# A change to a kernel

A Trainium2 kernel in raw Bass. Each change is traced through the code before it is run; then its result is given, and at the end why.

## The inputs

From the reference program:

~~~python
D_MODEL = 1024
BATCH = 1
SEQ = 256
DEPTH = 1
ATT_Q_HEADS = 8
ATT_KV_HEADS = 2
ATT_HEAD_DIM = 64
WINDOW = 128
ATT_BLOCK = 128
GLA_HEADS = 4
GLA_DK = 64
GLA_DV = 128
GLA_GATE_RANK = 16
GLA_GATE_NORMALIZER = 16.0
GLA_CHUNK = 64
N_EXPERTS = 32
TOP_K = 4
D_EXPERT = 1024
SWIGLU_LIMIT = 7.0
SWIGLU_ALPHA = 1.702
MOE_BLOCK = 128
NORM_EPS = 1e-6
ATT_WIDTH = ATT_Q_HEADS * ATT_HEAD_DIM
ATT_KV_WIDTH = ATT_KV_HEADS * ATT_HEAD_DIM
GLA_K_WIDTH = GLA_HEADS * GLA_DK
GLA_V_WIDTH = GLA_HEADS * GLA_DV
MIX_WIDTH = ATT_WIDTH + GLA_V_WIDTH
IN_SPLITS = (ATT_WIDTH, ATT_KV_WIDTH, ATT_KV_WIDTH, GLA_K_WIDTH, GLA_K_WIDTH, GLA_V_WIDTH, GLA_V_WIDTH, GLA_GATE_RANK)
IN_WIDTH = 2 * ATT_WIDTH + 2 * ATT_KV_WIDTH + 2 * GLA_K_WIDTH + 2 * GLA_V_WIDTH + GLA_GATE_RANK - ATT_WIDTH
HEAD_DIM = 64
D_MIX = D_MODEL
RG_WIDTH = 3 * D_MIX // 8
HG_WIDTH = 3 * D_MIX // 8
SC_WIDTH = D_MIX - RG_WIDTH - HG_WIDTH
RG_HEADS = RG_WIDTH // HEAD_DIM
HG_HEADS = HG_WIDTH // HEAD_DIM
def setup_inputs(seed=0):
    out = dict(first_inputs(seed))
    for name, value in second_inputs(seed + 1).items():
        if name != "x":
            out[name + "_2"] = value
    for name, value in third_inputs(seed + 2).items():
        if name != "x":
            out[name + "_3"] = value
    return out
def setup_inputs(seed=0):
    import zlib
    import numpy as np
    out = dict(_drawn_inputs(seed))
    spreads = {}
    factors = {'rg_b_r_2': 8.0, 'rg_b_i_2': 5.813}
    for name, (base, spread) in spreads.items():
        noise = np.random.default_rng([zlib.crc32(name.encode()), seed]).standard_normal(out[name].shape)
        drawn = base * np.exp(spread * noise) if base else spread * noise
        out[name] = __import__('jax').numpy.asarray(drawn.astype(out[name].dtype))
    for name, factor in factors.items():
        out[name] = (out[name] * factor).astype(out[name].dtype)
    return out
~~~

## The kernel

This version passes the check below. Parts that the changes do not touch are left out, as marked.

~~~python
from contextlib import ExitStack
import numpy as np
import concourse.bass as bass
from concourse import mybir
F32 = mybir.dt.float32
F32R = mybir.dt.float32r
I32 = mybir.dt.int32
ALU = mybir.AluOpType
ACT = mybir.ActivationFunctionType
AX = mybir.AxisListType
MUL, ADD, SUB, MAX, MIN = ALU.mult, ALU.add, ALU.subtract, ALU.max, ALU.min
T = 256
# ... lines 13 to 82 left out
class Mute:
# ... lines 84 to 87 left out
    copy_predicated = memset = dma_start = bn_stats = bn_aggr = If = nothing
# ... lines 89 to 95 left out
        self.sem, self.n, self.value, self.known, self.total = sem, 0, {}, None, 1
def flat(a):
    return a.rearrange("p a b -> p (a b)")
def two(a):
    return a.rearrange("p (a b) -> p a b", a=2)
# ... lines 101 to 104 left out
def over(ap, n):
    return ap.unsqueeze(1).to_broadcast([ap.shape[0], n, ap.shape[1]])
def along(ap, n):
    return ap.unsqueeze(2).to_broadcast([ap.shape[0], ap.shape[1], n])
class Plan:
    def __init__(self, nc, ctx, A, out):
        self.nc, self.ctx, self.A, self.out = nc, ctx, A, out
        self.counts, self.t, self.n_tiles = {}, {}, 0
        self.V, self.plist = {}, {}
# ... lines 114 to 117 left out
    def sb(self, name, shape, dt=F32, ctx=None):
        self.n_tiles += 1
        t = (ctx or self.ctx).enter_context(self.nc.sbuf_tensor(f"{name}_{self.n_tiles}", list(shape), dt))
        self.t[name] = t[tuple(slice(None) for _ in shape)]
        return self.t[name]
    def cc(self, name):
        tile, a, n = CONST_COLS[name]
        return self.t[tile][:, a:a + n]
# ... lines 126 to 130 left out
        self.drains, self.held, self.before, self.of = {}, {}, {}, {}
# ... lines 132 to 138 left out
    def up(self, name, *key, frees=None, by=1):
        sem = self.sem(name)
        c = self.counts[name]
        c.n += by
        if key:
            if key in c.value:
                raise ValueError(f"{name} {key} twice")
            c.value[key] = c.n
        if frees is not None:
            self.drains[frees] = (name, c.n)
        return sem, by
# ... lines 150 to 155 left out
    def total(self, name):
        return self.sem(name), self.counts[name].total
    def mark(self, name, *key):
        self.sem(name)
        self.counts[name].value[key] = self.counts[name].n
    def mm(self, *key):
        return self.at("mm_done", *key)
    def act(self, *key):
        return self.at("act_done", *key)
    def dve(self, *key):
        return self.at("dve_done", *key)
    def pool(self, *key):
        return self.at("pool_done", *key)
    def MM(self, *key):
        return self.up("mm_done", *key)
    def ACT(self, *key, frees=None):
        return self.up("act_done", *key, frees=frees)
    def DVE(self, *key, frees=None):
        return self.up("dve_done", *key, frees=frees)
    def POOL(self, *key):
        return self.up("pool_done", *key)
    def bank(self, e, *key, hold=False):
        b = self.rotation.pop(0)
        if not hold:
            self.rotation.append(b)
        old, self.held[b] = self.held.get(b), key
        self.of[key] = b
        if old is not None and self.known_drain is not None:
            name, value = self.known_drain[old]
            e.wait_ge(self.sem(name), value)
        return self.ps[b]
    def release(self, *key):
        self.rotation.append(self.of[key])
    def got(self, *key):
        return self.ps[self.of[key]]
    def unit(self, name, src, a, b):
# ... lines 192 to 194 left out
    def raw(self, name, src, a, b, flag, *key):
        self.raws[name] = (len(self.raws), len(self.loads), a, b)
        self.loads.append((src, a, b, flag, key))
# ... lines 198 to 200 left out
    def landed(self, j):
        return self.sem(f"landed{j % NSLOT}"), 16 * (j // NSLOT + 1)
    def raw_at(self, name):
        j = self.raws[name][1]
        return self.slot(j), self.landed(j)
    def border(self, name):
        self.raws[name] = (len(self.raws),)
    def past(self, engine, name):
        self.behind[engine] = self.raws[name][0] + 1
# ... lines 210 to 248 left out
def split_dve(k, e, upto):
    while k.may_split("dve", k.next_lo, upto):
        u = k.next_lo
        k.next_lo += 1
        e.wait_ge(*k.hi_at(u))
        e.tensor_tensor(k.half("lo", u), k.slot(k.units[u][0]), k.half("hi", u).bitcast(F32), SUB).then_inc(*k.up("lo_done"))
# ... lines 255 to 289 left out
def unit_mm(k, e, bank, u, xhi, xlo, tok=(), parts=None):
# ... lines 291 to 319 left out
    seen = set()
# ... lines 321 to 339 left out
    bank = k.bank(e, nm)
# ... lines 341 to 366 left out
        bank = k.bank(e, nm, c)
# ... lines 368 to 370 left out
def to_fm_act(k, e, nm, dst, ncol):
    for c in range(ncol):
        e.wait_ge(*k.mm(nm, c))
        e.activation(dst[:, c, :], k.got(nm, c)[:, 0:256], ACT.Copy).then_inc(*k.ACT(nm, c, frees=(nm, c)))
# ... lines 375 to 381 left out
def to_tok_act(k, e, nm, dst):
    for b in range(2):
        for i in range(2):
            e.wait_ge(*k.mm(nm, b, i))
            e.activation(dst[:, b, i * 512:(i + 1) * 512], k.got(nm, b, i)[:, :], ACT.Copy).then_inc(*k.ACT(nm, b, i, frees=(nm, b, i)))
def silu_dve(k, e, out, z, tmp, scale):
    e.scalar_tensor_tensor(tmp, tmp, 1.0, z, ADD, MUL).then_inc(*k.DVE())
    e.wait_ge(*k.dve())
    e.tensor_scalar(out, tmp, 0.5 * scale, None, MUL).then_inc(*k.DVE())
def conv_dve(k, e, out, src, taps, bias):
# ... lines 392 to 394 left out
    else:
        e.tensor_scalar(out, src, taps[-1], bias, MUL, ADD).then_inc(*k.DVE())
# ... lines 397 to 399 left out
def decay_pool(k, e, nm, S):
    e.memset(S.rearrange("p a b c -> p (a b c)"), 0.0).then_inc(*k.POOL(nm, "S"))
    for a in ("qe0", "qe1", "ke0", "ke1"):
        t = e.memset(k.t[nm + a], 0.0).then_inc(*k.POOL(nm, a))
# ... lines 404 to 408 left out
def decay_dve(k, e, nm, q, kk, g, n, S, tick=None):
    W = n * 256
    for r in (64, 128, 256):
        e.tensor_tensor_scan(k.t[f"{nm}P{r}"], k.cc(f"r{r}")[:, 0:W], flat(g), 0.0, MUL, ADD).then_inc(*k.DVE())
    e.wait_ge(*k.dve())
    for li in range(10):
        if 0 < li < 9:
# ... lines 416 to 421 left out
            e.tensor_tensor(E, P, P[:, :, h - 1:h].to_broadcast([128, nb, 2 * h]), SUB).then_inc(*k.DVE(nm, "E", li))
# ... lines 423 to 425 left out
            e.tensor_tensor(v(k.t[f"{nm}qe{i}"])[:, :, h:2 * h], v(flat(q))[:, :, h:2 * h], E[:, :, h:2 * h], MUL).then_inc(*k.DVE())
            e.tensor_tensor(v(k.t[f"{nm}ke{i}"])[:, :, 0:h], v(flat(kk))[:, :, 0:h], E[:, :, 0:h], MUL).then_inc(*k.DVE(nm, "level", li))
        if li > 0:
# ... lines 429 to 431 left out
            for c in range(n):
                for par in range(2):
# ... lines 434 to 438 left out
                    else:
                        mask = over(k.t["im"][:, pl, :], 2)
                        e.copy_predicated(S[:, 2 * c + par, 0:3:2, :], mask, two(bank[:, 0:256])).then_inc(*k.DVE(*key, frees=key))
def decay_act(k, e, nm, tick=None):
    for li in range(10):
        if 0 < li < 9:
# ... lines 445 to 448 left out
            e.activation(E, E, ACT.Exp, scale=-1.0).then_inc(*k.ACT(nm, "E", li))
# ... lines 450 to 489 left out
        bank = k.bank(e, nm, "s", job, h0)
# ... lines 491 to 493 left out
def score_dve(k, e, nm, job, i, nk, mask, scale, ntiles, prev, sink=None, gate=None):
# ... lines 495 to 499 left out
    for h0 in range(0, 4, per):
        hh = min(per, 4 - h0)
        e.wait_ge(*k.mm(nm, "s", job, h0))
        bank = k.got(nm, "s", job, h0)
        e.scalar_tensor_tensor(pv[:, h0:h0 + hh, :], bank[:, 0:hh * nk].rearrange("p (h k) -> p h k", h=hh), scale,
                               over(mask, hh), MUL, ADD).then_inc(*k.DVE(frees=(nm, "s", job, h0)))
# ... lines 506 to 508 left out
    if sink is not None:
        e.tensor_tensor(m[:, 0:4], m[:, 0:4], sink, MAX).then_inc(*k.DVE())
        e.wait_ge(*k.dve())
        e.tensor_tensor(m[:, 4:8], sink, m[:, 0:4], SUB).then_inc(*k.DVE(nm, "sink", job))
    e.tensor_tensor(pv, pv, along(m[:, 0:4], nk), SUB).then_inc(*k.DVE(nm, "less", job))
# ... lines 514 to 533 left out
def turn_pe(k, e, nm, job, i, nk, ntiles):
    pv = k.t[f"{nm}pt{i % ntiles}"][:, 0:4 * nk].rearrange("p (h k) -> p h k", h=4)
    e.wait_ge(*k.dve(nm, "p", job))
    for k0 in range(0, nk, 128):
        kn = min(128, nk - k0)
        bank = k.bank(e, nm, "turn", job, k0)
        for h in range(4):
            t = e.transpose(bank[0:kn, h * 128:(h + 1) * 128], pv[:, h, k0:k0 + kn], k.cc("ident"))
        t.then_inc(*k.MM(nm, "turn", job, k0))
    k.mark("mm_done", nm, "t", job)
def turn_act(k, e, nm, job, nk, outs, taken, owner):
    for k0 in range(0, nk, 128):
# ... lines 546 to 551 left out
        e.activation(outs[x % len(outs)][0:kn, :], k.got(nm, "turn", job, k0)[0:kn, :], ACT.Copy).then_inc(*k.ACT(nm, "turn", job, k0, frees=(nm, "turn", job, k0)))
def heads_out_act(k, e, nm, owner, o, gi, n):
    e.wait_ge(*k.mm(nm, "pv", owner))
    bv = k.got(nm, "pv", owner)[0:64, :].rearrange("p (c par t) -> p par c t", par=2, t=128)
    for par in range(2):
        e.activation(o[par * 64:par * 64 + 64, 2 * gi:2 * gi + 2, n * 128:(n + 1) * 128], bv[:, par], ACT.Copy).then_inc(*k.ACT(frees=(nm, "pv", owner)))
def add_x_dve(k, e, nm, x, n_groups, unit_of=None):
    for g in range(n_groups):
        u = k.first[nm] + g
        split_dve(k, e, u + 3)
        xc = flat(pair(x, g))
# ... lines 563 to 565 left out
    d = "abcd"[:len(A[n].shape)]
    return A[n].rearrange(" ".join(d) + " -> (" + " ".join(d) + ")")
def param_groups(A):
    one = [("c", DM), ("b_ada", 6 * DM)] + [(n, DM) for n in ("g_pre_mix", "g_post_mix", "g_pre_ffn", "g_post_ffn")] \
        + [("b_gla_gate", 256), ("g_gla_norm", 128)]
    second = [(n, int(np.prod(A[n].shape))) for n in (
        "norm_mix_gain_2", "rg_conv_w_2", "rg_conv_b_2", "rg_b_r_2", "rg_b_i_2", "rg_lambda_2",
# ... lines 573 to 578 stand in the diff
    rows, where = 0, []
    for name, n in names:
        where.append((name, n, rows))
        rows += (n + 127) // 128
    nt = (rows + 127) // 128
    PT = k.sb(f"PT{g}", [128, nt * 128], F32, ctx)
    PR = [k.sb(f"PR{g}_{i}", [128, 128], F32, early) for i in range(nt)]
    moves = []
    for name, n, r0 in where:
        ap = flat_param(k.A, name)
        k.V[name] = PT[:, r0:r0 + (n + 127) // 128]
# ... lines 590 to 600 left out
def params_load(k, e, g):
    e.wait_ge(*k.dve("params", "zero", g))
    for out, src in k.plist[g][2]:
        e.dma_start(out, src).then_inc(*k.up(f"params{g}", by=16))
# ... lines 605 to 608 left out
def params_pe(k, e, g):
    e.wait_ge(*k.total(f"params{g}"))
    for i, t in enumerate(k.plist[g][1]):
        e.transpose(k.bank(e, "params", g, i)[:, 0:128], t, k.cc("ident")).then_inc(*k.MM("params", g, i))
def params_dve(k, e, g):
# ... lines 614 to 617 left out
    k.mark("dve_done", "params", g)
def start_pe(k, e):
    e.wait_ge(*k.total("ident_in"))
    e.wait_ge(*k.dve("ones"))
    params_pe(k, e, 0)
def start_act(k, e):
    A, t, n = k.A, k.t, 128
    e.dma_start(t["const"][:, 0:n], A["const_f"][:, 0:n]).then_inc(*k.up("ident_in", by=16))
    params_load(k, e, 0)
    e.dma_start(t["tin"], A["x"][0].rearrange("(b p) n -> p b n", p=128)).then_inc(*k.up("x_in", by=16))
    for r in range(2):
        e.dma_start(t["b1"][r * NE:(r + 1) * NE, :], A["b_mlp1"][0]).then_inc(*k.up("b1_in", by=16))
    for out, src in ((t["sinks"], A["sinks"][0].partition_broadcast(128)), (t["br"], A["b_router"][0].partition_broadcast(128)),
                     (t["wup"], A["w_gla_gate_up"][0]), (t["wr"], wview(A["w_router"][0])), (t["b2"], A["b_mlp2"][0])):
        e.dma_start(out, src).then_inc(*k.up("small_in", by=16))
    e.dma_start(t["const"][:, n:], A["const_f"][:, n:]).then_inc(*k.up("const_in", by=16))
    e.dma_start(t["early"], A["const_e"]).then_inc(*k.up("const_in", by=16))
    masks = A["const_i"].rearrange("p (a b) -> p a b", a=9)
    e.dma_start(t["im"], masks[:, 0:8, :]).then_inc(*k.up("const_in", by=16))
    e.dma_start(t["causal"], masks[:, 8, :]).then_inc(*k.up("const_in", by=16))
# ... lines 638 to 640 left out
    e.activation(t["sc"], k.V["c"], ACT.Tanh, scale=0.5).then_inc(*k.ACT("c"))
def start_dve(k, e):
    t = k.t
    e.memset(t["ones"], 1.0 / DM).then_inc(*k.DVE())
    e.memset(t["one1"], 1.0).then_inc(*k.DVE())
    e.memset(t["o128"], 1.0 / 128).then_inc(*k.DVE("ones"))
# ... lines 647 to 651 left out
    silu_dve(k, e, t["sc"], k.V["c"], t["sc"], 1.0)
    k.mark("dve_done", "c")
# ... lines 654 to 661 left out
def ada_pe(k, e, i):
    u, landed = k.raw_at(("ada", i))
    bank = k.bank(e, "ada", i)
    e.wait_ge(*landed)
# ... lines 666 to 668 left out
def ada_act(k, e, i):
# ... lines 670 to 672 left out
    e.activation(k.t[f"row{i % 2}"][0:1, :], k.got("ada", i)[0:1, 0:256], ACT.Copy).then_inc(*k.ACT("ada", i, frees=("ada", i)))
# ... lines 674 to 689 left out
def first_pe(k, e):
# ... lines 691 to 696 left out
    e.wait_ge(*k.total("x_in"))
    to_fm_pe(k, e, "x", k.t["tin"], KC)
    flip_pe(k, e, 7)
    e.wait_ge(*k.total("b1_in"))
    bank = k.bank(e, "b1T")
# ... lines 702 to 713 left out
def first_dve(k, e):
    t = k.t
    e.wait_ge(*k.mm("b1T"))
    e.tensor_copy(flat(t["b1T"]), k.got("b1T")[:, :]).then_inc(*k.DVE(frees=("b1T",)))
    meet(k, e, DVE_, "first")
    k.past("dve", ("ada", 7))
def modulated_act(k, e, nm, x, shift):
    t = k.t
    rms_act(k, e, nm, x, t["sq"], t["rs"])
    for c in range(0, KC, 2):
        e.wait_ge(*k.dve(nm, "out", c))
        e.activation(t["xn"][:, c, :], t["xn"][:, c, :], ACT.Identity, bias=shift[:, c:c + 1]).then_inc(*k.ACT(nm, "shift", c))
def modulated_dve(k, e, nm, x, scale, shift):
# ... lines 727 to 729 left out
    for c in range(1, KC, 2):
        e.tensor_scalar(t["xn"][:, c, :], t["xn"][:, c, :], shift[:, c:c + 1], None, ADD).then_inc(*k.DVE(nm, "shift", c))
def pre1_pe(k, e):
# ... lines 733 to 735 left out
    e.wait_ge(*k.total("const_in"))
    e.wait_ge(*k.total("small_in"))
def pre1_act(k, e):
    e.wait_ge(*k.dve("mod", 0))
    modulated_act(k, e, "pre1", k.t["x"], k.t["mod"][:, 0:8])
    e.wait_ge(*k.total("const_in"))
    e.wait_ge(*k.total("small_in"))
def pre1_dve(k, e):
    t = k.t
    e.wait_ge(*k.mm("flip", 7))
    e.tensor_tensor(t["mod"][:, 0:16], k.mod_bank[:, 0:16], k.V["b_ada"][:, 0:16], ADD).then_inc(*k.DVE())
    e.wait_ge(*k.dve())
    e.scalar_tensor_tensor(t["s1"], t["mod"][:, 8:16], 1.0, k.V["g_pre_mix"], ADD, MUL).then_inc(*k.DVE("mod", 0))
# ... lines 749 to 752 left out
    e.wait_ge(*k.total("const_in"))
    e.wait_ge(*k.total("small_in"))
# ... lines 755 to 766 left out
def mixer_in_act(k, e):
    t = k.t
    for i in range(4):
        e.wait_ge(*k.dve("pre1", "shift", 2 * i + 1))
        e.wait_ge(*k.act("pre1", "shift", 2 * i))
        e.activation(pair(t["m_hi"], i), pair(t["xn"], i), ACT.Copy).then_inc(*k.ACT("m_parts", "hi", i))
    for g in range(10):
# ... lines 774 to 778 left out
        bank = k.got("w_in", g)[:, :]
        if g == 3:
            e.activation(flat(t["gq"]), bank, ACT.Copy, scale=0.125).then_inc(*k.ACT("w_in", g, frees=("w_in", g)))
        elif g == 4:
            e.activation(flat(t["gk"]), bank, ACT.Copy).then_inc(*k.ACT("w_in", g, frees=("w_in", g)))
        elif g in (5, 6):
# ... lines 785 to 799 left out
        bank = k.got("w_in", g)
# ... lines 801 to 812 left out
    bank = k.bank(e, "gla", "gate")
# ... lines 814 to 820 left out
        bank = k.bank(e, "gla", "out", h0)
# ... lines 822 to 883 left out
        bank = k.bank(e, "swa", "pv", job)
# ... lines 885 to 954 left out
    k.sb("causal", [128, 128], I32)
# ... lines 956 to 966 left out
    sb = lambda name, *sh: k.sb(name, sh, F32, ctx)
# ... lines 968 to 1022 left out
    bank = k.bank(e, "logits")
# ... lines 1024 to 1028 left out
    bank, tri, one = k.bank(e, "places"), k.cc("tri"), t["one1"]
# ... lines 1030 to 1045 left out
    bank = k.bank(e, "gT")
# ... lines 1047 to 1051 left out
    bank = k.bank(e, "perm")
# ... lines 1053 to 1057 left out
        for hf in range(2):
# ... lines 1059 to 1069 left out
        for hf in range(2):
# ... lines 1071 to 1097 left out
    bank = k.got("places")
# ... lines 1099 to 1106 left out
    both = slice(0, 2 * NE)
# ... lines 1108 to 1116 left out
    one = slice(0, NE)
# ... lines 1118 to 1136 left out
    bank = k.got("perm")[:, :].rearrange("p (i e) -> p i e", i=16)
# ... lines 1138 to 1157 left out
    bank = k.bank(e, "xg", n)
# ... lines 1159 to 1164 left out
    bank = k.bank(e, "G", n)
# ... lines 1166 to 1209 left out
        bank = k.got("up", n, j)
        e.tensor_scalar(t[f"sx{j}"], bank[:, 0:512:2], 7.0, None, MIN).then_inc(*k.DVE("gate", "x", n, j))
        e.tensor_scalar(a[:, j * 256:(j + 1) * 256], bank[:, 1:512:2], 7.0, -7.0, MIN, MAX).then_inc(*k.DVE(frees=("up", n, j)))
# ... lines 1213 to 1225 left out
    bank = k.bank(e, "aT", n)
# ... lines 1227 to 1325 left out
        for hf in range(2):
# ... lines 1327 to 1459 left out
        bank = k.bank(e, "moe_y", i)
# ... lines 1461 to 1555 left out
    e.activation(e1, e1, ACT.Exp, scale=-1.0).then_inc(*k.ACT("rg", "e1"))
# ... lines 1557 to 1570 left out
def rglru_dve(k, e):
    t, V, sm = k.t, k.V, k.t["rg_sm"]
# ... lines 1573 to 1628 left out
        bank = k.bank(e, "hg", "out", c)
# ... lines 1630 to 1637 left out
    e.activation(f, f, ACT.Exp, scale=-1.0).then_inc(*k.ACT("hg", "f"))
# ... lines 1639 to 1733 left out
def conv_ffn_act(k, e):
# ... lines 1735 to 1739 left out
    for i in range(NFF):
# ... lines 1741 to 1743 left out
        for half in range(2):
# ... lines 1745 to 1747 left out
            for j in range(2):
                ch = half * 22 + 2 * i + j
# ... lines 1750 to 1775 left out
def conv_ffn_dve(k, e):
# ... lines 1777 to 1779 left out
    for i in range(NFF):
        g, s = t[f"cv{i % 2}"], t[f"cs{i % 2}"]
        for half in range(2):
            split_dve(k, e, k.cf_up[i][half] + 3)
            for j in range(2):
                ch = half * 22 + 2 * i + j
# ... lines 1786 to 1834 left out
    A = k.A
    sb = lambda name, *sh: k.sb(name, sh, F32, ctx)
# ... lines 1837 to 1871 left out
        for i, bank in enumerate(banks):
# ... lines 1873 to 1879 left out
def norm_act(k, e, nm, ln):
    t, mv = k.t, k.t["moments"]
    gain, bias = k.V[ln + "_g_3"], k.V[ln + "_b_3"]
    def std(b):
# ... lines 1884 to 1888 left out
    for h in range(2):
        cols = slice(h * 512, (h + 1) * 512)
        e.activation(t["unit"][:, 0, cols], t["xa"][:, 0, cols], ACT.Identity, bias=mv[:, 0, 2:3], scale=mv[:, 0, 1:2]).then_inc(*k.ACT(nm, "unit", 0, h))
    std(1)
    for c in range(KC):
        if c % 2 == 0:
            e.wait_ge(*k.mm(nm, "turn", c // 2))
        e.activation(t["x_hi"][:, c, :], k.got(nm, "turn", c // 2)[:, c % 2 * 256:(c % 2 + 1) * 256], ACT.Identity,
                     bias=bias[:, c:c + 1], scale=gain[:, c:c + 1]).then_inc(*k.ACT(nm, "hi", c))
def sums_dve(k, e, nm, u, scale, b, h):
# ... lines 1899 to 1901 left out
    e.scalar_tensor_tensor(xa, k.got(nm, "acc", b, h)[:, :], scale, xa, MUL, ADD).then_inc(*k.DVE(frees=(nm, "acc", b, h)))
    e.wait_ge(*k.dve())
    e.bn_stats(t["stats"][:, b, h, :], xa).then_inc(*k.DVE())
def var_dve(k, e, nm, b):
    t, mv = k.t, k.t["moments"]
    e.wait_ge(*k.dve())
    e.bn_aggr(mv[:, b, 0:2], t["stats"][:, b, :, :].rearrange("p a b -> p (a b)")).then_inc(*k.DVE())
    e.wait_ge(*k.dve())
    e.tensor_scalar(mv[:, b, 1:2], mv[:, b, 1:2], 1e-5, None, ADD).then_inc(*k.DVE(nm, "var", b))
def rstd_dve(k, e, nm, b):
    mv = k.t["moments"]
    e.wait_ge(*k.act(nm, "std", b))
    e.reciprocal(mv[:, b, 1:2], mv[:, b, 1:2]).then_inc(*k.DVE())
    e.wait_ge(*k.dve())
    e.scalar_tensor_tensor(mv[:, b, 2:3], mv[:, b, 0:1], -1.0, mv[:, b, 1:2], MUL, MUL).then_inc(*k.DVE(nm, "shift", b))
def norm_dve(k, e, nm, ln, u, scale):
    t, mv = k.t, k.t["moments"]
    gain, bias = k.V[ln + "_g_3"], k.V[ln + "_b_3"]
# ... lines 1920 to 1928 left out
    for h in range(2):
        cols = slice(h * 512, (h + 1) * 512)
        e.tensor_scalar(t["unit"][:, 1, cols], t["xa"][:, 1, cols], mv[:, 1, 0:1], mv[:, 1, 1:2], SUB, MUL).then_inc(*k.DVE(nm, "unit", 1, h))
    for i in range(4):
# ... lines 1933 to 1937 left out
        e.tensor_tensor(pair(t["x_lo"], i), pair(t["x"], i), pair(t["x_hi"], i).bitcast(F32), SUB).then_inc(*k.DVE(nm, "lo", i))
def last_norm_act(k, e, nm):
    t, mv = k.t, k.t["moments"]
    e.activation(t["warm"], k.cc("ident")[:, 0:1], ACT.Sqrt).then_inc(*k.ACT())
    for b in range(2):
        e.wait_ge(*k.dve(nm, "var", b))
        e.activation(mv[:, b, 1:2], mv[:, b, 1:2], ACT.Sqrt).then_inc(*k.ACT(nm, "std", b))
def last_norm_dve(k, e, nm, u, scale):
    t, mv = k.t, k.t["moments"]
    def centre(b):
        e.scalar_tensor_tensor(t["unit"][:, b, :], t["xa"][:, b, :], mv[:, b, 0:1], t["rows"][:, 0, :], SUB, MUL).then_inc(*k.DVE())
    def finish(b):
        e.wait_ge(*k.act(nm, "std", b))
        e.reciprocal(mv[:, b, 1:2], mv[:, b, 1:2]).then_inc(*k.DVE())
        e.wait_ge(*k.dve())
        e.scalar_tensor_tensor(t["unit"][:, b, :], t["unit"][:, b, :], mv[:, b, 1:2], t["rows"][:, 1, :], MUL, ADD).then_inc(*k.DVE("out", b))
    e.wait_ge(*k.pool(nm, "x"))
    e.wait_ge(*k.total("rows_in"))
# ... lines 1956 to 1965 left out
def out_sp(k, e):
    for b in range(2):
        e.wait_ge(*k.dve("out", b))
        e.dma_start(k.out[0, b * 128:(b + 1) * 128, :], k.t["unit"][:, b, :]).then_inc(*k.up("out_done", by=16))
    e.wait_ge(*k.total("out_done"))
def rows_act(k, e, nm, ln):
    e.wait_ge(*k.pool(nm, "x"))
    for i, n in enumerate("gb"):
        e.dma_start(k.t["rows"][:, i, :], k.A[f"{ln}_{n}_3"].partition_broadcast(128)).then_inc(*k.up("rows_in", ln, n, by=16))
def residual_pool(k, e, nm, prev, ln):
    t = k.t
    e.wait_ge(*k.at("rows_in", ln, "b"))
    e.tensor_scalar(t["rows"], t["rows"], ALPHA, None, MUL).then_inc(*k.POOL())
    e.wait_ge(*k.dve(prev, "lo", 3))
    e.wait_ge(*k.pool())
    for b in range(2):
        e.tensor_tensor(t["xa"][:, b, :], t["unit"][:, b, :], t["rows"][:, 0, :], MUL).then_inc(*k.POOL())
        e.wait_ge(*k.pool())
        e.tensor_tensor(t["xa"][:, b, :], t["xa"][:, b, :], t["rows"][:, 1, :], ADD).then_inc(*(k.POOL(nm, "x") if b else k.POOL()))
# ... lines 1985 to 2037 left out
def ffn3_pe(k, e, nm, prev):
# ... lines 2039 to 2042 left out
    for i in range(NFF + 1):
        if i == 0 and prev != "x3":
            first_units_pe(k, e, [k.bank(e, nm, 0, half) for half in range(2)], ups[0][0], ((), ()), prev)
        elif i < NFF:
# ... lines 2047 to 2055 left out
def ffn3_act(k, e, nm, ln):
    ups, downs = k.ffn3[nm]
    for i in range(NFF):
        s = k.t[f"tmp{i % 2}"]
# ... lines 2060 to 2063 left out
        e.activation(flat(s), k.got(nm, i, 0)[:, :], ACT.Tanh, scale=0.5).then_inc(*k.ACT(nm, "tanh", i))
# ... lines 2065 to 2074 left out
def ffn3_dve(k, e, nm):
    ups, downs = k.ffn3[nm]
    for i in range(NFF):
        s = k.t[f"tmp{i % 2}"]
        sf = flat(s)
        split_dve(k, e, ups[i][0] + 3)
        e.wait_ge(*k.act(nm, "tanh", i))
        e.scalar_tensor_tensor(sf, sf, 1.0, k.got(nm, i, 0)[:, :], ADD, MUL).then_inc(*k.DVE(frees=(nm, i, 0)))
        split_dve(k, e, ups[i][1] + 3)
        e.wait_ge(*k.used(ups[i][1]))
        e.wait_ge(*k.dve())
        e.scalar_tensor_tensor(sf, sf, 0.5, k.got(nm, i, 1)[:, :], MUL, MUL).then_inc(*k.DVE(nm, "s", i, frees=(nm, i, 1)))
        parts_dve(k, e, (nm, i), s, k.t[f"act_hi{i % 2}"], k.t[f"act_lo{i % 2}"])
        if i:
            split_dve(k, e, downs[i - 1] + 3)
def first_residual_act(k, e):
    for b in range(2):
# ... lines 2092 to 2098 stand in the diff
def gmlp_pe(k, e):
    t = k.t
# ... lines 2101 to 2119 stand in the diff
                for b in range(2):
                    m = e.matmul(bank[a:a + n, j * 256 + b * 128:j * 256 + (b + 1) * 128], t["gv3"][:, b, ch, a:a + n], t["wT"][:, g, :])
        m.then_inc(*k.MM("gm", "mix", i))
    for i in range(GM_AHEAD):
        project(i)
    acc = acc_banks(k, e, "gm")
    for i in range(13):
        if i < 12:
            mix(i)
        if i + GM_AHEAD < 12:
            project(i + GM_AHEAD)
        if i:
            s = (i - 1) % 2
            e.wait_ge(*k.dve(("gm", i - 1), "lo", 0))
            rows_pe(k, e, "gm", acc, k.gm_out[i - 1], t[f"act_hi{s}"], t[f"act_lo{s}"], i == 1, i == 12)
# ... lines 2135 to 2162 stand in the diff
            e.wait_ge(*k.dve("gm", "times", i))
            if i >= 2:
                e.wait_ge(*k.used(k.gm_out[i - 2]))
            parts_act(k, e, ("gm", i), t[f"tmp{i % 2}"], t[f"act_hi{i % 2}"])
        if i + GM_AHEAD < 12:
            project(i + GM_AHEAD)
        if i:
# ... lines 2170 to 2172 left out
def gmlp_dve(k, e):
    t = k.t
    v, mv = t["gv3"], t["mv"]
    for g in range(12):
        split_dve(k, e, k.first["gm_v"] + g + 3)
        if g % 2:
            i = g // 2
# ... lines 2180 to 2223 stand in the diff
        parts_dve(k, e, ("gm", i), o, t[f"act_hi{i % 2}"], t[f"act_lo{i % 2}"])
    for i in range(13):
        if i < 12:
            mix(i)
        if i + GM_AHEAD < 12:
            split_dve(k, e, k.gm_u[i + GM_AHEAD] + 3)
        if 0 < i < 12:
            split_dve(k, e, k.gm_out[i - 1] + 3)
# ... lines 2232 to 2238 stand in the diff
def rope_act(k, e, nm):
    i = k.ropes.index(nm)
    if i >= 2:
        e.wait_ge(*k.dve("rope", k.ropes[i - 2]))
    e.activation(flat(k.t[f"raw{i % 2}"]), k.got("nsa", nm)[:, :], ACT.Copy, scale=0.125 if nm < 4 else 1.0).then_inc(*k.ACT("rope", nm, frees=("nsa", nm)))
def rope_dve(k, e, nm):
    i, t = k.ropes.index(nm), k.t
    raw, tmp = t[f"raw{i % 2}"], t[f"rtmp{i % 2}"]
    e.wait_ge(*k.mm("rope", nm))
    e.tensor_tensor(tmp, two(k.got("rope", nm)[:, :]), over(k.cc("sin"), 2), MUL).then_inc(*k.DVE(frees=("rope", nm)))
    e.tensor_tensor(raw, raw, over(k.cc("cos"), 2), MUL).then_inc(*k.DVE())
    e.wait_ge(*k.dve())
    if nm < 4:
        e.tensor_tensor(t["nq"][:, 2 * nm:2 * nm + 2, :], raw, tmp, ADD).then_inc(*k.DVE("rope", nm))
        return
    d = t["ks" if nm == 6 else "kw"]
    for par in range(2):
        lo = par * 64
        for half in range(2):
            e.tensor_tensor(d[half * 64:half * 64 + 64, par:4:2, :], raw[lo:lo + 64, :, :], tmp[lo:lo + 64, :, :], ADD) \
                .then_inc(*(k.DVE("rope", nm) if par + half == 2 else k.DVE()))
NSA_TOK = (14, 15, 18, 19, 20)
def nsa_in_pe(k, e):
    t = k.t
    first_units_pe(k, e, [k.bank(e, "nsa", g) for g in range(2)], k.first["nsa"], ((), ()), "l1_ffn1")
    for g in range(2, 11):
# ... lines 2265 to 2274 left out
        elif g == 8:
            compressed_k_pe(k, e)
        elif g == 9:
            turned_k_pe(k, e)
            hidden_pe(k, e, "v")
        elif g == 10:
# ... lines 2281 to 2284 left out
def nsa_in_act(k, e):
    t = k.t
    for g in range(11):
# ... lines 2288 to 2292 left out
        bank = k.got("nsa", g)
        if g in k.ropes:
            rope_act(k, e, g)
        elif g in (7, 9):
            d = t["vs" if g == 7 else "vw"]
            e.activation(d.rearrange("p b (j c) -> p j b c", j=2), bank[:, :].rearrange("p (j b c) -> p j b c", j=2, b=2), ACT.Copy) \
                .then_inc(*k.ACT(frees=("nsa", g)))
        else:
            e.activation(t["gt"], bank[:, 0:256].rearrange("p (b c) -> p b c", b=2)[:, :, 0:48], ACT.Tanh, scale=0.5).then_inc(*k.ACT("nsa", "gates", frees=("nsa", g)))
# ... lines 2302 to 2304 left out
        elif g == 8:
            compressed_k_act(k, e)
        elif g == 9:
            hidden_v_act(k, e)
    e.activation(t["identr"], k.cc("ident"), ACT.Copy).then_inc(*k.ACT())
    e.activation(t["maskr"], k.cc("cau0"), ACT.Copy).then_inc(*k.ACT())
    meet(k, e, ACT_, "nsa_in")
def nsa_in_dve(k, e):
    t = k.t
    for g in range(11):
        u = k.first["nsa"] + g
        split_dve(k, e, u + 3)
        if g in (4, 5):
            e.wait_ge(*k.used(u))
            for par in range(2):
                e.tensor_copy(t["nkc" if g == 4 else "nvc"][:, par:4:2, :], two(k.got("nsa", g)[par * 64:par * 64 + 64, :])).then_inc(*k.DVE(frees=("nsa", g)))
            blocks_dve(k, e, "kv"[g - 4])
        elif g in k.ropes:
# ... lines 2323 to 2330 left out
def hidden_load_act(k, e, nm):
    W1 = k.A[f"l1_nsa_cmp_w1_{nm}_3"].rearrange("l d n -> (l d) n").rearrange("(k p) n -> p k n", p=128)
    e.dma_start(k.t["cw1"], W1).then_inc(*k.up("hidden_in", nm, by=16))
def compress_load_act(k, e):
    hidden_load_act(k, e, "k")
    W2 = [k.A[f"l1_nsa_cmp_w2_{nm}_3"].rearrange("(k p) n -> p k n", p=128) for nm in "kv"]
    for half in range(2):
        e.dma_start(k.t["cw2k"][:, :, half, :], W2[0]).then_inc(*k.up("cmp_in", by=16))
    e.dma_start(k.t["cw2v"], W2[1]).then_inc(*k.up("cmp_in", by=16))
def blocks_dve(k, e, nm):
# ... lines 2341 to 2345 left out
        for hf in range(2):
# ... lines 2347 to 2351 left out
    e.tensor_tensor(blk, blk, along(k.V[f"l1_nsa_cmp_pe_{nm}_3"], 60), ADD).then_inc(*k.DVE("cmp", "blk", nm))
# ... lines 2353 to 2357 left out
        bank = k.bank(e, "cmp", nm, h)
# ... lines 2359 to 2361 left out
def hidden_k_act(k, e):
    for h in range(2):
        e.wait_ge(*k.mm("cmp", "k", h))
        e.activation(k.t["hck"][:, h, :], k.got("cmp", "k", h)[:, 0:60], ACT.Gelu_apprx_tanh).then_inc(*k.ACT("cmp", "k", h, frees=("cmp", "k", h)))
# ... lines 2366 to 2371 left out
def compressed_k_pe(k, e):
    t, bank = k.t, k.bank(e, "cmp", "k", "out")
    e.wait_ge(*k.act("cmp", "k", 1))
    e.wait_ge(*k.total("cmp_in"))
# ... lines 2376 to 2378 left out
def compressed_k_act(k, e):
    e.wait_ge(*k.mm("cmp", "k", "out"))
    e.activation(k.t["rot"], k.got("cmp", "k", "out")[:, 0:60], ACT.Copy).then_inc(*k.ACT("cmp", "rot", frees=("cmp", "k", "out")))
# ... lines 2382 to 2392 left out
    t, bank = k.t, k.bank(e, "cmp", "v", "out")
# ... lines 2394 to 2398 left out
def compressed_v_dve(k, e):
    bank = k.got("cmp", "v", "out")[0:60, 0:256].rearrange("p (g d) -> p g d", g=4)
    mask = k.cc("heads")[0:60, :].unsqueeze(1).unsqueeze(3).to_broadcast([60, 4, 4, 64])
    e.wait_ge(*k.mm("cmp", "v", "out"))
    e.tensor_tensor(k.t["vcm"], bank.unsqueeze(2).to_broadcast([60, 4, 4, 64]), mask, MUL).then_inc(*k.DVE("cmp", "v", frees=("cmp", "v", "out")))
# ... lines 2404 to 2413 left out
def short_dve(k, e, n, step):
# ... lines 2415 to 2418 left out
    if step == 0:
# ... lines 2420 to 2426 left out
        e.tensor_tensor(pv, pv, along(mx, 15), SUB).then_inc(*k.DVE("short", "less", n))
# ... lines 2428 to 2442 left out
    bank = k.bank(e, "short", "turn", n)
# ... lines 2444 to 2446 left out
def short_turn_act(k, e, n):
    e.wait_ge(*k.mm("short", "turn", n))
    e.activation(k.t[f"spT{n}"], k.got("short", "turn", n)[0:60, :], ACT.Copy).then_inc(*k.ACT("short", "turn", n, frees=("short", "turn", n)))
NSA_JOBS = [(1, g, (s,)) for g in range(4) for s in range(2)] + [(0, g, (0, 1)) for g in range(4)]
def job_scores_pe(k, e, x):
# ... lines 2452 to 2454 left out
    for cc in range(2):
# ... lines 2456 to 2460 left out
    for par in range(2):
        late = banks[par][:, :].rearrange("p (a k) -> p a k", k=nk)[:, :, n * 128:nk]
        e.matmul(late, t["identr"], over(t["maskr"], 512 // nk), start=False, stop=True, skip_group_check=True).then_inc(*k.MM("att", "s", x, par))
# ... lines 2464 to 2470 left out
def job_exp_act(k, e, x):
# ... lines 2472 to 2475 left out
    for par in range(2):
        e.wait_ge(*k.dve("att", "max", x, par))
        for a in range(w):
            i = par * w + a
            e.activation(t[f"ap{x % 3}"][:, i * nk:(i + 1) * nk], k.got("att", "s", x, par)[:, a * nk:(a + 1) * nk], ACT.Exp,
                         bias=t[f"amx{x % 4}"][:, i:i + 1], accum_out=t[f"asm{x % 4}"][:, i:i + 1]) \
# ... lines 2482 to 2491 left out
def job_diag_pool(k, e, x):
# ... lines 2493 to 2496 left out
    e.tensor_tensor(k.t[f"adg{x % 2}"][:, 0:w, :], over(k.cc("ident"), w), along(k.t[f"asm{x % 4}"][:, 0:w], 128), MUL).then_inc(*k.POOL("att", "d", x))
# ... lines 2498 to 2501 left out
        bank = k.bank(e, "att", "t", x, par)
# ... lines 2503 to 2513 left out
def job_turn_act(k, e, x):
# ... lines 2515 to 2517 left out
    e.activation(job_out(k, x, 1), k.got("att", "t", x, 1)[:, :], ACT.Copy).then_inc(*k.ACT("att", "t", x, frees=("att", "t", x, 1)))
# ... lines 2519 to 2521 left out
        bank = k.bank(e, "att", "o", n, g, hold=True)
        e.wait_ge(*k.act("short", "turn", n))
        e.wait_ge(*k.dve("cmp", "v"))
        for cc in range(2):
            e.matmul(bank[:, cc * 128:(cc + 1) * 128], t["vcm"][:, g, 2 * cc:2 * cc + 2, :].rearrange("p a d -> p (a d)"), t[f"spT{n}"][:, g * 128:(g + 1) * 128],
                     start=cc == 0, stop=False, skip_group_check=True)
    bank = k.got("att", "o", n, g)
# ... lines 2529 to 2531 left out
        src, b, cc = (0, i % 2, i // 2) if n else (i // 2, 0, i % 2)
# ... lines 2533 to 2539 left out
def job_parts_act(k, e, x):
    n, g, sets = NSA_JOBS[x]
    if sets[-1] == 1:
        e.wait_ge(*k.mm("att", "pv", x))
        e.activation(pair(k.t["x_hi"], g)[:, :, n * 128:(n + 1) * 128], two(k.got("att", "o", n, g)[:, 0:256]), ACT.Copy).then_inc(*k.ACT("att", "hi", n, g))
# ... lines 2545 to 2587 left out
def nsa_dve(k, e):
# ... lines 2589 to 2602 left out
    for g in range(3):
        split_dve(k, e, k.first["nsa_out"] + g + 3)
# ... lines 2605 to 2610 left out
def lay_block3(k, ctx):
    A = k.A
    for n in ("xa", "unit", "rows"):
        k.sb(n, [128, 2, DM], F32, ctx)
    k.sb("stats", [128, 2, 2, 6], F32, ctx), k.sb("moments", [128, 2, 3], F32, ctx), k.sb("warm", [128, 1], F32, ctx)
# ... lines 2616 to 2618 left out
    for i in range(2):
        k.sb(f"tmp{i}", [128, 2, 256], F32, ctx)
    k.ffn3 = {"l0_ffn1": swiglu_units(k, A["l0_ffn1_w_in_3"], A["l0_ffn1_w_out_3"])}
    with ExitStack() as c:
        lay_gmlp(k, c)
    for n in ("l0_ffn2", "l1_ffn1"):
        k.ffn3[n] = swiglu_units(k, A[n + "_w_in_3"], A[n + "_w_out_3"])
    with ExitStack() as c:
        lay_nsa(k, c)
    k.ffn3["l1_ffn2"] = swiglu_units(k, A["l1_ffn2_w_in_3"], A["l1_ffn2_w_out_3"])
def lay_gmlp(k, c):
# ... lines 2630 to 2652 stand in the diff
        if i:
            k.gm_out.append(len(k.units))
            k.unit("gm_out", Wo[:, 2 * i - 2:2 * i, :], 2, DM)
def lay_nsa(k, c):
    A = k.A
    b4 = lambda name, *sh: k.sb(name, sh, F32, c)
    k.ropes = [0, 1, 2, 3, 6, 8]
# ... lines 2660 to 2665 left out
    with ExitStack() as cx:
# ... lines 2667 to 2670 left out
        for i in range(2):
            bx(f"raw{i}", 128, 2, 256), bx(f"rtmp{i}", 128, 2, 256)
            k.t[f"blk{i}"] = flat(k.t["rows"])[:, i * 960:(i + 1) * 960].rearrange("p (a b) -> p a b", a=16)
# ... lines 2674 to 2680 left out
    spare = flat(k.t["unit"]).rearrange("p (n a) -> p n a", n=4)
    k.nsa_outs = [spare[:, i, :] for i in range(4)] + [flat(k.t[f"tmp{i}"]) for i in range(2)]
    for i in range(4):
        k.unit("nsa_out", wview(A["l1_nsa_w_out_3"])[:, 2 * i:2 * i + 2, :], 2, DM)
def program_pe(k, e):
# ... lines 2686 to 2703 left out
    ffn3_pe(k, e, "l0_ffn1", "x3")
    norm_pe(k, e, "l0_ffn1")
# ... lines 2706 to 2713 left out
def program_act(k, e):
# ... lines 2715 to 2724 left out
    experts_act(k, e)
    overflow_act(k, e)
    moe_out_act(k, e)
    block2_in_act(k, e)
    rglru_act(k, e)
    hgrn_act(k, e)
    mix2_out_act(k, e)
# ... lines 2732 to 2737 stand in the diff
    compress_load_act(k, e)
    ffn3_act(k, e, "l0_ffn2", "l0_ln3")
    norm_act(k, e, "l0_ffn2", "l0_ln3")
    ffn3_act(k, e, "l1_ffn1", "l1_ln1")
    norm_act(k, e, "l1_ffn1", "l1_ln1")
    nsa_in_act(k, e)
    nsa_act(k, e)
    ffn3_act(k, e, "l1_ffn2", "l1_ln3")
    last_norm_act(k, e, "l1_ffn2")
def program_dve(k, e):
# ... lines 2748 to 2766 left out
    ffn3_dve(k, e, "l0_ffn1")
    norm_dve(k, e, "l0_ffn1", "l0_ln1", last["l0_ffn1"], 0.5)
# ... lines 2769 to 2777 left out
def program_pool(k, e):
# ... lines 2779 to 2781 left out
    for i in (1, 2, 3):
        meet(k, e, POOL_, "mixer", i)
    for n in ("post1", "experts", "post2", "z", "rg"):
        meet(k, e, POOL_, n)
    decay_pool(k, e, "hg", k.t["hS"])
    for n in ("hg", "mix2", "cf", "ple_gate", "ple_proj", "fin2"):
# ... lines 2788 to 2794 stand in the diff
    residual_pool(k, e, "l1_ffn1", "l0_ffn2", "l0_ln3")
    residual_pool(k, e, "nsa", "l1_ffn1", "l1_ln1")
    meet(k, e, POOL_, "nsa_in")
    nsa_pool(k, e)
    residual_pool(k, e, "l1_ffn2", "nsa", "l1_ln2")
def program_sp(k, e):
# ... lines 2801 to 2841 left out
    arrays, A = {}, {}
# ... lines 2843 to 2845 left out
        A[name] = nc.dram_tensor("in_" + name, a.shape, mybir.dt.from_np(a.dtype), kind="ExternalInput").ap()
# ... lines 2847 to 2856 left out
~~~

## The check

Each version is built for the chip and then run in the instruction-level simulator with its race detector on. The run must end, and the outputs must be finite and agree with the reference within bounds. A version can fail by a data race, a semaphore race, a deadlock, NaN or inf, wrong values, a read of memory that it has not written, or a refusal by the build. The simulator fills memory that was never written with NaN and refuses most reads of bytes that still belong to an earlier tile.

## Change 1, to the kernel above

~~~diff
--- before.py
+++ after.py
@@ -573,6 +573,7 @@
         "hg_lower_bounds_2", "sc_conv_w_2", "mix_out_gain_2", "norm_ffn_gain_2", "ffn_conv_w_2",
         "final_norm_gain_2")]
     third = [(f"l{l}_ln{i}_{a}_3", DM) for l in range(2) for i in (1, 2, 3) for a in "gb"]
+    third += [(f"l0_gm_ln_{a}_3", 3072) for a in "gb"]
     third += [(n, 2048) for n in ("l1_nsa_cmp_pe_k_3", "l1_nsa_cmp_pe_v_3")]
     return one, second, third
 def lay_params(k, g, names, early, ctx):
@@ -2092,7 +2093,7 @@
         for i in range(2):
             e.wait_ge(*k.mm("x3", b, i))
             e.activation(k.t["xa"][:, b, i * 512:(i + 1) * 512], k.got("x3", b, i)[:, :], ACT.Copy, scale=ALPHA).then_inc(*k.ACT("x3", "tok", b, i, frees=("x3", b, i)))
-GM_AHEAD = 5
+GM_AHEAD = 2
 def gm_groups(ch):
     g = [(ch * 128 + h * 64) // 192 for h in range(2)]
     return [(0, 128, g[0])] if g[0] == g[1] else [(0, 64, g[0]), (64, 64, g[1])]
@@ -2101,19 +2102,25 @@
     first_units_pe(k, e, [k.bank(e, "gm_v", g) for g in range(2)], k.first["gm_v"], ((0, 1), (0, 1)), "l0_ffn1")
     for g in range(2, 12):
         unit_mm(k, e, k.bank(e, "gm_v", g), k.first["gm_v"] + g, t["x_hi"], t["x_lo"], (0, 1))
-    ws, landed = k.raw_at("gm_w_s")
-    e.wait_ge(*landed)
-    for g0 in range(4):
-        bank = k.bank(e, "gm", "wT", g0)
-        for i in range(4):
-            m = e.transpose(bank[:, i * 128:(i + 1) * 128], ws[:, 4 * g0 + i, :], k.cc("ident"))
-        m.then_inc(*k.MM("gm", "wT", g0))
+        if g == 4:
+            e.wait_ge(*k.total("gm_in"))
+            for g0 in range(4):
+                bank = k.bank(e, "gm", "wT", g0)
+                for i in range(4):
+                    m = e.transpose(bank[:, i * 128:(i + 1) * 128], t["wsum"][:, 4 * g0 + i, :], k.cc("ident"))
+                m.then_inc(*k.MM("gm", "wT", g0))
+        elif g == 6:
+            e.wait_ge(*k.dve("gm", "wT"))
+            e.wait_ge(*k.pool("gm", "ones"))
+            for g0 in range(4):
+                e.matmul(k.bank(e, "gm", "wsum", g0)[:, :], t["gones"], t["wT"][:, 4 * g0:4 * g0 + 4, :].rearrange("p a b -> p (a b)")).then_inc(*k.MM("gm", "wsum", g0))
     def project(i):
         unit_mm(k, e, k.bank(e, "gm", "u", i), k.gm_u[i], t["x_hi"], t["x_lo"])
     def mix(i):
         bank = k.bank(e, "gm", "mix", i)
-        if i == 0:
-            e.wait_ge(*k.dve("gm", "v"))
+        if i % 2 == 0:
+            e.wait_ge(*k.act("gm", "unit", i // 2))
+            e.wait_ge(*k.dve("gm", "unit", i // 2))
         for j in range(2):
             ch = 2 * i + j
             for a, n, g in gm_groups(ch):
@@ -2135,28 +2142,38 @@
     acc_free(k, "gm")
     meet(k, e, PE_, "gm")
     norm_pe(k, e, "gm")
+def gm_load_act(k, e):
+    e.dma_start(k.t["wsum"], k.A["l0_gm_w_s_3"].rearrange("g t s -> t g s")).then_inc(*k.up("gm_in", by=16))
+    e.dma_start(k.t["gbs"], k.A["l0_gm_b_s_3"].partition_broadcast(128)).then_inc(*k.up("gm_in", by=16))
 def gmlp_act(k, e):
-    t = k.t
-    e.dma_start(t["gbs"], k.A["l0_gm_b_s_3"].partition_broadcast(128)).then_inc(*k.up("gm_bs_in", by=16))
+    t, mv = k.t, k.t["mv"]
     for g in range(12):
         u = k.first["gm_v"] + g
         split_act(k, e, u + 3)
         e.wait_ge(*k.used(u))
         e.activation(t["gv3"][:, :, 2 * g:2 * g + 2, :].rearrange("p b j c -> p j b c"),
                      k.got("gm_v", g)[:, :].rearrange("p (j b c) -> p j b c", j=2, b=2), ACT.Gelu_apprx_tanh).then_inc(*k.ACT("gm_v", g, frees=("gm_v", g)))
-    k.past("act", "gm_w_s")
+        if g == 7:
+            for g0 in range(4):
+                e.wait_ge(*k.mm("gm", "wsum", g0))
+                e.activation(t["wsum"][:, 4 * g0:4 * g0 + 4, :].rearrange("p a b -> p (a b)"), k.got("gm", "wsum", g0)[:, :], ACT.Copy) \
+                    .then_inc(*k.ACT("gm", "wsum", g0, frees=("gm", "wsum", g0)))
     def project(i):
         u = k.gm_u[i]
         split_act(k, e, u + 3)
-        if i >= 6:
-            e.wait_ge(*k.dve("gm", "times", i - 6))
+        if i >= 4:
+            e.wait_ge(*k.dve("gm", "times", i - 4))
         e.wait_ge(*k.used(u))
-        e.activation(flat(t[f"gel{i % 6}"]), k.got("gm", "u", i)[:, :], ACT.Gelu_apprx_tanh).then_inc(*k.ACT("gm", "u", i, frees=("gm", "u", i)))
+        e.activation(flat(t[f"gel{i % 4}"]), k.got("gm", "u", i)[:, :], ACT.Gelu_apprx_tanh).then_inc(*k.ACT("gm", "u", i, frees=("gm", "u", i)))
+    e.activation(t["warm"], k.cc("ident")[:, 0:1], ACT.Sqrt).then_inc(*k.ACT())
+    e.wait_ge(*k.dve("gm", "var"))
+    e.activation(mv[:, :, 1:2], mv[:, :, 1:2], ACT.Sqrt).then_inc(*k.ACT("gm", "std"))
+    e.wait_ge(*k.dve("gm", "shift"))
+    for i in range(6):
+        v = t["gv3"][:, 0, 4 * i:4 * i + 4, :].rearrange("p a c -> p (a c)")
+        e.activation(v, v, ACT.Identity, bias=mv[:, 0, 2:3], scale=mv[:, 0, 1:2]).then_inc(*k.ACT("gm", "unit", i))
     for i in range(GM_AHEAD):
         project(i)
-    e.wait_ge(*k.dve("gm", "var"))
-    e.activation(t["mv"][:, :, 1:2], t["mv"][:, :, 1:2], ACT.Sqrt).then_inc(*k.ACT("gm", "std"))
-    k.past("act", "gm_b")
     rows_act(k, e, "gm", "l0_ln2")
     for i in range(13):
         if i < 12:
@@ -2180,44 +2197,36 @@
             e.wait_ge(*k.act("gm_v", g))
             for b in range(2):
                 e.bn_stats(t["gst"][:, b, i, :], v[:, b, 4 * i:4 * i + 4, :].rearrange("p a c -> p (a c)")).then_inc(*k.DVE())
-    e.wait_ge(*k.pool("gm", "wT"))
-    for g0 in range(4):
-        e.wait_ge(*k.mm("gm", "wT", g0))
-        e.copy_predicated(t["wT"][:, 4 * g0:4 * g0 + 4, :], over(t["causal"], 4),
-                          k.got("gm", "wT", g0)[:, :].rearrange("p (a b) -> p a b", a=4)).then_inc(*k.DVE(frees=("gm", "wT", g0)))
-    k.past("dve", "gm_w_s")
-    for i in range(GM_AHEAD):
-        split_dve(k, e, k.gm_u[i] + 3)
+        if g == 5:
+            e.wait_ge(*k.pool("gm", "wT"))
+            for g0 in range(4):
+                e.wait_ge(*k.mm("gm", "wT", g0))
+                e.copy_predicated(t["wT"][:, 4 * g0:4 * g0 + 4, :], over(t["causal"], 4),
+                                  k.got("gm", "wT", g0)[:, :].rearrange("p (a b) -> p a b", a=4)).then_inc(*k.DVE(frees=("gm", "wT", g0)))
+            k.mark("dve_done", "gm", "wT")
     e.wait_ge(*k.dve())
     for b in range(2):
-        e.bn_aggr(mv[:, b, :], t["gst"][:, b, :, :].rearrange("p a b -> p (a b)")).then_inc(*k.DVE())
+        e.bn_aggr(mv[:, b, 0:2], t["gst"][:, b, :, :].rearrange("p a b -> p (a b)")).then_inc(*k.DVE())
     e.wait_ge(*k.dve())
     e.tensor_scalar(mv[:, :, 1:2], mv[:, :, 1:2], 1e-5, None, ADD).then_inc(*k.DVE("gm", "var"))
     e.wait_ge(*k.act("gm", "std"))
     e.reciprocal(mv[:, :, 1:2], mv[:, :, 1:2]).then_inc(*k.DVE())
     e.wait_ge(*k.dve())
-    for b in range(2):
-        vf = v[:, b, :, :].rearrange("p a b -> p (a b)")
-        e.tensor_scalar(vf, vf, mv[:, b, 0:1], mv[:, b, 1:2], SUB, MUL).then_inc(*k.DVE())
-    for n, op in (("g", MUL), ("b", ADD)):
-        for hf in range(2):
-            w, landed = k.raw_at(f"gm_{n}{hf}")
-            vh = v[:, :, hf * 12:hf * 12 + 12, :].rearrange("p b a c -> p b (a c)")
-            e.wait_ge(*landed)
-            e.wait_ge(*k.dve())
-            e.tensor_tensor(vh, vh, w.to_broadcast([128, 2, 1536]), op).then_inc(*k.DVE("gm", n, hf))
-    k.past("dve", "gm_b")
-    k.mark("dve_done", "gm", "v")
-    bs = t["gbs"]
-    e.wait_ge(*k.total("gm_bs_in"))
+    e.scalar_tensor_tensor(mv[:, 0, 2:3], mv[:, 0, 0:1], -1.0, mv[:, 0, 1:2], MUL, MUL).then_inc(*k.DVE("gm", "shift"))
+    for i in range(6):
+        vf = v[:, 1, 4 * i:4 * i + 4, :].rearrange("p a b -> p (a b)")
+        e.tensor_scalar(vf, vf, mv[:, 1, 0:1], mv[:, 1, 1:2], SUB, MUL).then_inc(*k.DVE("gm", "unit", i))
+    for i in range(GM_AHEAD):
+        split_dve(k, e, k.gm_u[i] + 3)
     def mix(i):
-        o, u, bank = t[f"tmp{i % 2}"], t[f"gel{i % 6}"], k.got("gm", "mix", i)
+        o, u, bank = t[f"tmp{i % 2}"], t[f"gel{i % 4}"], k.got("gm", "mix", i)
+        if i == 0:
+            e.wait_ge(*k.pool("gm", "mbias"))
         e.wait_ge(*k.mm("gm", "mix", i))
         for j in range(2):
-            for a, n, g in gm_groups(2 * i + j):
-                e.tensor_tensor(two(o[a:a + n, j, :]), two(bank[a:a + n, j * 256:(j + 1) * 256]),
-                                bs[a:a + n, g:g + 1, :].to_broadcast([n, 2, 128]), ADD).then_inc(*k.DVE(frees=("gm", "mix", i)))
-        k.mark("dve_done", "gm", "bias", i)
+            ch = 2 * i + j
+            e.scalar_tensor_tensor(two(o[:, j, :]), two(bank[:, j * 256:(j + 1) * 256]), k.V["l0_gm_ln_g_3"][:, ch:ch + 1],
+                                   over(t["mbias"][:, ch, :], 2), MUL, ADD).then_inc(*k.DVE(frees=("gm", "mix", i)))
         e.wait_ge(*k.act("gm", "u", i))
         e.wait_ge(*k.dve())
         e.tensor_tensor(o, u, o, MUL).then_inc(*k.DVE("gm", "times", i))
@@ -2232,7 +2241,19 @@
     meet(k, e, DVE_, "gm")
     norm_dve(k, e, "gm", "l0_ln2", k.gm_out[11], 1.0)
 def gmlp_pool(k, e):
-    e.memset(k.t["wT"], 0.0).then_inc(*k.POOL("gm", "wT"))
+    t = k.t
+    e.memset(t["wT"], 0.0).then_inc(*k.POOL("gm", "wT"))
+    e.memset(t["gones"], 1.0).then_inc(*k.POOL("gm", "ones"))
+    residual_pool(k, e, "gm", "l0_ffn1", "l0_ln1")
+    for g0 in range(4):
+        e.wait_ge(*k.act("gm", "wsum", g0))
+    for ch in range(24):
+        for a, n, g in gm_groups(ch):
+            e.wait_ge(*k.pool())
+            e.tensor_scalar(t["mbias"][a:a + n, ch, :], t["wsum"][a:a + n, g, :], k.V["l0_gm_ln_b_3"][a:a + n, ch:ch + 1], None, MUL).then_inc(*k.POOL())
+            e.wait_ge(*k.pool())
+            e.tensor_tensor(t["mbias"][a:a + n, ch, :], t["mbias"][a:a + n, ch, :], t["gbs"][a:a + n, g, :], ADD).then_inc(*k.POOL())
+    k.mark("pool_done", "gm", "mbias")
 def rope_pe(k, e, nm):
     e.wait_ge(*k.act("rope", nm))
     e.matmul(k.bank(e, "rope", nm)[:, :], k.cc("perm"), flat(k.t[f"raw{k.ropes.index(nm) % 2}"])).then_inc(*k.MM("rope", nm))
@@ -2630,23 +2651,18 @@
     A = k.A
     Wi, Wo = wview(A["l0_gm_w_in_3"]), wview(A["l0_gm_w_out_3"])
     k.sb("gv3", [128, 2, 24, 128], F32, c), k.sb("gst", [128, 2, 6, 6], F32, c)
-    k.sb("wT", [128, 16, 128], F32, c), k.sb("mv", [128, 2, 2], F32, c)
-    for i in range(6):
+    k.sb("wT", [128, 16, 128], F32, c), k.sb("mv", [128, 2, 3], F32, c)
+    for i in range(4):
         k.sb(f"gel{i}", [128, 2, 256], F32, c)
-    k.sb("gbs", [128, 16, 128], F32, c)
+    k.sb("gbs", [128, 16, 128], F32, c), k.sb("wsum", [128, 16, 128], F32, c), k.sb("mbias", [128, 24, 128], F32, c)
+    k.sb("gones", [128, 128], F32, c)
     lin_units(k, "gm_v", A["l0_gm_w_in_3"], 3072, DM, c_begin=3072)
-    k.raw("gm_w_s", A["l0_gm_w_s_3"].rearrange("g t s -> t g s"), 16, 128, "mm_done", "gm", "wT", 3)
     k.gm_u, k.gm_out = [], []
     def project(i):
         k.gm_u.append(len(k.units))
         k.unit("gm_u", Wi[:, :, i * 256:(i + 1) * 256], 8, 256)
     for i in range(GM_AHEAD):
         project(i)
-    for n in "gb":
-        for hf in range(2):
-            k.raw(f"gm_{n}{hf}", A[f"l0_gm_ln_{n}_3"][hf * 1536:(hf + 1) * 1536].rearrange("(a n) -> a n", a=1).partition_broadcast(128),
-                  1, 1536, "dve_done", "gm", n, hf)
-    k.border("gm_b")
     for i in range(13):
         if i + GM_AHEAD < 12:
             project(i + GM_AHEAD)
@@ -2732,6 +2748,7 @@
     conv_ffn_act(k, e)
     parts_act(k, e, "x3", k.t["x"], k.t["x_hi"])
     first_residual_act(k, e)
+    gm_load_act(k, e)
     ffn3_act(k, e, "l0_ffn1", "l0_ln1")
     norm_act(k, e, "l0_ffn1", "l0_ln1")
     gmlp_act(k, e)
@@ -2788,7 +2805,6 @@
         meet(k, e, POOL_, n)
     e.wait_ge(*k.act("x3", "tok", 1, 1))
     e.memset(k.t["rows"], 0.0).then_inc(*k.POOL("l0_ffn1", "x"))
-    residual_pool(k, e, "gm", "l0_ffn1", "l0_ln1")
     gmlp_pool(k, e)
     meet(k, e, POOL_, "gm")
     residual_pool(k, e, "l0_ffn2", "gm", "l0_ln2")
~~~

### Trace

1. Diff, hunk by hunk.
 - `param_groups`: `third` gains two 3072-long vectors, 48 more rows.
 - `GM_AHEAD` goes 5 → 2.
 - `gmlp_pe`: transposes read `t["wsum"]` after `gm_in`, at g == 4. A matmul with `gones` fills four banks at g == 6. `mix` waits on `unit` keys.
 - `gm_load_act`: two early DMAs on `gm_in`.
 - `gmlp_act`: copies `wsum` out after g == 7, `gel` has 4 slots, and half of the normalisation moves here.
 - `gmlp_dve`: `wT` filled after g == 5, units for b = 1, gain and bias fused in `mix`.
 - `gmlp_pool`: `gones`, then `residual_pool`, then `mbias`.
 - `lay_gmlp`: tiles changed, raws and border removed.

2. Parameter rows. Before: 12·8 + 2·16 = 128 rows, nt = 1. Now: 96 + 24 + 24 + 32 = 176 rows, nt = 2. The bias vector takes rows 120 to 143, crossing the 128-row tile. Is a vector split over two PR tiles handled? The move-building lines are left out. The printed `ch = half * 22 + 2 * i + j` implies 44 channel columns, and `ffn_conv_w_2` with several taps makes the second group long too. `params_pe` loops over every tile. `V["l0_gm_ln_g_3"][:, ch]` is row ch, so partition p holds element ch·128 + p, which is the channel layout of the mix output. No fault shows.

3. The algebra. The old value was `((v-m)·r·g + b)` mixed by `wT`, plus `bs`. The new one is g·mix(unit) + b·sum_s wT[s,t] + bs[g,t]. `gones` is all 1.0, so `matmul(bank, gones, wT[...])` puts the sum over s on all 128 partitions, after masking (`dve("gm","wT")`). A mix output partition is a channel, so gain and bias are per-partition scalars: legal pointers. `gm_groups` picks g per 64-row half for `mbias`, as for the mix matmul. Chunk 1: 128//192 = 0, 192//192 = 1, two halves. Chunk 23: 2944//192 = 15, 3008//192 = 15, one group. The values agree.

4. `wsum` has two lives: weights, then sums. Can the ACT copy overwrite weights still being read? ACT waits `k.mm("gm","wsum",g0)`; PE issued that after all four transpose groups, and the Trainium skill's TensorE page says matmuls start and complete in program order. Closed. The four g0 copies write separate 512-wide ranges.

5. `gm_in`: two DMAs of 16, and PE waits the total, 32, so both have landed in full. Pool reads `gbs` without its own wait on `gm_in`, but it waits `act("gm","wsum",g0)`, which follows `mm`, which follows PE's wait. The order carries through.

6. Do the DMA destinations and the earlier memsets hit live bytes? `gm_load_act` follows `first_residual_act`, which already writes `xa`, also a block 3 tile. Pool's `wT` and `gones` memsets now run before `residual_pool`'s wait on `dve(prev,"lo",3)`, so that wait no longer protects them. Before them stand the `fin2` meet and `act("x3","tok",1,1)`. l0_ffn1 runs in that interval, but its `tmp`, `unit`, `xa` and `rows` are outer tiles of `lay_block3`, disjoint from `lay_gmlp`'s. Meet's body and block 2's ends are left out; `rows` is memset under the same waits.

7. Bank rotation, eight banks numbered from v0. v0–v4 take 0–4, wT0–2 take 5–7, wT3 takes 0 (waits ACT v0). v5 takes 1, v6 takes 2, wsum0–1 take 3–4 (v3, v4), wsum2–3 take 5–6 (wT0, wT1), v7 takes 7, v8 takes 0, v11 takes 3 (wsum0).
 DVE drains wT after `act("gm_v",5)`; PE issues v5 before it first needs a wT drain. ACT drains wsum after v7, and PE does not need wsum0's bank until v11. No cycle.

8. Split look-ahead. DVE at g = 5 has split to about u+3 before blocking on wT, which covers v5 to v7. ACT blocks on wsum only after g = 7's splits. PE's path to wsum3 needs v6 only. Closed.

9. After the loop. ACT: Sqrt waits `("gm","var")`. DVE waits `("gm","std")`, reciprocates, waits itself, writes `mv[:,0,2:3]` as "shift". ACT waits "shift", which also follows the reciprocal. `mv` is now [128,2,3] and `bn_aggr` writes only 0:2, so column 2 of b = 0 is written before it is read; column 2 of b = 1 is never read. ACT and DVE units cover b = 0 and b = 1, six pieces of four chunks; mix(i) reads chunks 2i, 2i+1, in unit i//2, and PE waits both keys at even i. Mix 11 is in unit 5, waited at i = 10.

10. Removed blocks. `raw_at("gm_w_s")`, `gm_b` and every `past` on them vanish together. Key ("gm","bias",i): no printed waiter. `gm_bs_in` goes along with its wait. Is any new key entered twice? `norm_act` uses (nm,"unit",0,h) and `rstd_dve` (nm,"shift",b), longer tuples than ("gm","unit",i) and ("gm","shift"). Distinct.

11. Main loop with GM_AHEAD 2. If the accumulators take four banks, four rotate: mix(i) reuses mix(i−2)'s, u(i+2) reuses u(i)'s. ACT drained u(i) earlier; DVE drains mix(i−2) with its last `frees`. `gel{i % 4}`: project(4) waits times 0, already waited at loop trips 0 and 2. Layout order u0, u1, u2, u3, out0, u4, out1 matches PE's order mix, project, rows.

12. `mbias`: Pool waits `k.pool()` between its dependent instructions, and the mark takes the count after the last `tensor_tensor`. DVE waits `pool("gm","mbias")` at i = 0. Pool depends on ACT wsum and on `residual_pool`, neither of which depends on mix. `residual_pool`'s `rows_in` comes from ACT in l0_ffn1, and `rows_act("gm",…)` waits `pool("gm","x")`, which Pool signals unblocked. Pool touches only SBUF, as the GPSIMD page requires. The DVE instruction has a single PSUM tensor input.

13. Space: +8 KiB `wsum`, +12 KiB `mbias`, +0.5 KiB `gones`, −4 KiB for two `gel`: about 16.5 KiB per partition, plus 0.5 KiB for PT and the same for PR. The total cannot be formed from the printed lines.

14. Weighing. No fault was followed to a failure. The riskiest new access is the reuse of `wsum`, closed by `e.wait_ge(*k.mm("gm", "wsum", g0))`. Next come the earlier writes into gmlp's tiles, resting on the `fin2` meet, and the unseen space total. The forecast is that it passes.

Verdict before the run: it passes the check (chance of passing: 82 in 100).

### Result

The version passed the check. It also gave the right result on a Trainium2 chip.

## Why change 1 passed

A near version failed with a data race:

~~~text
RaceCondition: Serialization hazard (Pool instruction with Q7 core 0 reading SBUF partitions 64-79 then Pool instruction with Q7 core 4 reading SBUF partitions 64-79): the earlier instruction is Pool instruction #29 and engine Pool is only synchronized with Pool instructions through #28 when the current instruction issues; two Q7 cores both reading, or both writing, the same 16 SBUF partitions at the same time can corrupt data and hang the Pool engine (seen on trn2 hardware). Make the Pool engine wait for the earlier instruction's completion before it issues the current one.
Earlier instruction:
[cut]
~~~

From that version to this one:

~~~diff
--- before.py
+++ after.py
@@ -2250,4 +2250,5 @@
     for ch in range(24):
         for a, n, g in gm_groups(ch):
+            e.wait_ge(*k.pool())
             e.tensor_scalar(t["mbias"][a:a + n, ch, :], t["wsum"][a:a + n, g, :], k.V["l0_gm_ln_b_3"][a:a + n, ch:ch + 1], None, MUL).then_inc(*k.POOL())
             e.wait_ge(*k.pool())
~~~

The riskiest place is Pool's `mbias` loop. `gm_groups(1)` gives (0, 64) and (64, 64), since 128//192 = 0 and 192//192 = 1; `gm_groups(2)` gives (0, 128). So a `tensor_tensor` starting at partition 64 is followed by a `tensor_scalar` starting at 0. Q7 cores are counted from the operand's start partition, so core 0 of the first and core 4 of the second both read partitions 64-79.

The two touch different `mbias` chunks, so no data dependency asks for a wait. The rule comes from the message: two Q7 cores both reading, or both writing, the same 16 partitions need the earlier instruction finished. The Trainium skill's GPSIMD page supplies the ground: consecutive Pool instructions are no barrier between cores.

The near version lacked exactly the `e.wait_ge(*k.pool())` before `tensor_scalar`. Its message says core 0, then core 4, on 64-79, with Pool synchronized only through #28 while the earlier is #29. That fits the remaining wait covering `tensor_scalar` but not the `tensor_tensor` after it. The pair is likely chunk 1's second half, then chunk 2; the message's instructions are cut. In this version the wait stands before every `tensor_scalar`. The message calls the hazard seen on trn2 hardware; this version was right on a chip too.

The trace in hindsight. Step 12 decided it by noting that "Pool waits `k.pool()` between its dependent instructions". It missed that the wait before `tensor_scalar` serves instructions without a data dependency: the start partition moves from 64 to 0 there, and no step tested Q7 cores against start partitions. So the true risk was closed only incidentally.

Step 11, under its own four-bank assumption, is false for the first trips and the last: "mix(i) reuses mix(i−2)'s, u(i+2) reuses u(i)'s". After u0, u1 and four accumulators, mix 0 and u2 take the two other banks, and mix 1 takes u0's; the pattern holds from mix 2 to mix 10 and from u3 to u11. Trip 10 projects nothing, since `i + GM_AHEAD < 12` fails, so mix 11 takes u10's bank and not mix 9's.

Steps 2, 6, 8, 11 and 13 rested on left-out lines; the pass settles the parameter split over two tiles and the space doubt for this build.

To carry over. When a loop of Pool instructions moves between operands starting at partition 0 and at partition 64, check for a wait on Pool's own completion between each pair that shares partitions, even where both only read or touch different data.
